# A change to a kernel

A Trainium2 kernel in raw Bass. Each change is traced through the code before it is run; then its result is given, and at the end why.

## The inputs

From the reference program:

~~~python
D_MODEL = 1024
BATCH = 1
SEQ = 1024
DEPTH = 1
A_HEADS = 4
A_QK_DIM = 64
A_WIDTH = A_HEADS * 2 * A_QK_DIM
Q_BLOCK = 128
N_BUCKETS = 32
MAX_DISTANCE = 128
B_HEADS = 4
B_HEAD_DIM = 64
B_WIDTH = B_HEADS * B_HEAD_DIM
B_DECAY_LORA = 64
B_AAA_LORA = 64
B_GATE_LORA = 128
B_LNX_EPS = 64e-5
C_GROUPS = 4
C_GROUP_DIM = 64
C_WIDTH = C_GROUPS * C_GROUP_DIM
CHUNK = 128
A_COLS = 3 * A_WIDTH
B_COLS = 3 * B_WIDTH + B_DECAY_LORA + B_AAA_LORA + B_GATE_LORA
C_COLS = 2 * C_WIDTH
IN_COLS = A_COLS + B_COLS + C_COLS
MIX_WIDTH = A_WIDTH + B_WIDTH + C_WIDTH
N_EXPERTS = 64
TOP_K = 8
N_GROUPS = 8
TOPK_GROUPS = 4
EXPERTS_PER_GROUP = N_EXPERTS // N_GROUPS
D_EXPERT = 256
D_SHARED = 256
ROUTED_SCALE = 2.5
EXPERT_BLOCK = 256
RMS_EPS = 1e-6
kernel_name = 'hybrid_diffattn_rwkv7_gmlp_moe_block'
~~~

The reference program's inputs, by name, type and shape:

~~~text
x: float32 [1, 1024, 1024]
c: float32 [1, 1024]
w_ada: float32 [1, 1024, 6144]
b_ada: float32 [1, 6144]
norm_pre_mix: float32 [1, 1024]
norm_post_mix: float32 [1, 1024]
norm_pre_ffn: float32 [1, 1024]
norm_post_ffn: float32 [1, 1024]
w_in: float32 [1, 1024, 3072]
w_out: float32 [1, 1024, 1024]
rel_bias_table: float32 [32, 4]
diff_lambda: float32 [1, 4, 64]
diff_subln: float32 [1, 128]
rwkv_mu: float32 [1, 1024]
rwkv_w0: float32 [1, 256]
rwkv_w2: float32 [1, 64, 256]
rwkv_a0: float32 [1, 256]
rwkv_a2: float32 [1, 64, 256]
rwkv_g2: float32 [1, 128, 256]
rwkv_k_k: float32 [1, 256]
rwkv_k_a: float32 [1, 256]
rwkv_r_k: float32 [1, 4, 64]
rwkv_lnx_g: float32 [1, 256]
rwkv_lnx_b: float32 [1, 256]
gmlp_ln_g: float32 [1, 256]
gmlp_ln_b: float32 [1, 256]
gmlp_w_s: float32 [1, 4, 128, 128]
gmlp_b_s: float32 [1, 4, 128]
router_w: float32 [1, 1024, 64]
router_bias: float32 [1, 64]
exp_w1: float32 [1, 64, 1024, 256]
exp_w3: float32 [1, 64, 1024, 256]
exp_w2: float32 [1, 64, 256, 1024]
shared_w1: float32 [1, 1024, 256]
shared_w3: float32 [1, 1024, 256]
shared_w2: float32 [1, 256, 1024]
~~~

## The kernel

This version passes the check below. Parts that the changes do not touch are left out, as marked.

~~~python
import concourse.bass as bass
from concourse import mybir
from contextlib import ExitStack
import math
import numpy as np
F32 = mybir.dt.float32
F32R = mybir.dt.float32r
ALU = mybir.AluOpType
ACT = mybir.ActivationFunctionType
AX = mybir.AxisListType
P = 128
D = 1024
S = 1024
NT = S // P
KC = D // P
BANK = 512
# ... lines 17 to 31 left out
class Steps:
    def __init__(self, eng, sem):
        self.eng, self.sem, self.n = eng, sem, 0
    def then(self, ins):
        self.n += 1
        ins.then_inc(self.sem, 1)
        self.eng.wait_ge(self.sem, self.n)
    def restart(self):
        self.eng.sem_inc(self.sem, 1)
        self.eng.sem_clear(self.sem)
        self.n = 0
def project(nc, io, dr, keep):
# ... lines 44 to 47 left out
    HALF = 2 * D
    GELU_AT = lambda t: 5 + 4 * t
    ADA_AT = [u for u in range(5, 6 * UNITS) if u % 5 in (0, 2, 4)][:2 * KC]
    with ExitStack() as ctx:
        sb = lambda n, s, dt=F32: ctx.enter_context(nc.sbuf_tensor(n, s, dt))
        spent = keep["spent"]
        def sem(n):
            spent.append(ctx.enter_context(nc.semaphore(n)))
            return spent[-1]
# ... lines 57 to 60 left out
        w_high = [sb(f"w_in_high{j}", [P, KC, BANK], F32R) for j in range(2)]
        w_low = [nc.alloc_sbuf_tensor_at(f"w_in_low{j}", [P, KC, BANK], F32R, offset=w_at + j * KC * BANK * 4) for j in range(2)]
        acc = [sb(f"ada_sum{j}", [P, HALF]) for j in range(2)]
# ... lines 64 to 69 left out
        scale, shift = sb("scale_col", [P, KC]), sb("shift_col", [P, KC])
        mod, modT = sb("mod_col", [P, 4 * KC]), sb("mod_rows", [4 * KC, P])
        xs, st = sb("x_stats", [P, 3, NT]), sb("z_stats", [P, 5])
# ... lines 73 to 81 left out
        ident, upper, eps = keep["ident"], keep["upper"], keep["eps"]
# ... lines 83 to 97 left out
        w_in = [[sem(f"w_in{j}_{i}") for i in range(4)] for j in range(2)]
# ... lines 99 to 107 left out
        act_step, dve_step = sem("act_step"), sem("dve_step")
# ... lines 109 to 114 left out
        block = ctx.enter_context(nc.Block())
        @block.sync
        def _(sp):
# ... lines 118 to 164 left out
            for h in range(AH):
                src = bass.AP(by_dist.tensor, h * P * 3 * P + P - 1, [[3 * P - 1, P], [1, 2 * P]])
                sp.dma_start(keep["bias"][:, h, :], src).then_inc(bias_in, 16)
# ... lines 168 to 173 left out
        def _(pool):
            def load_ada(n):
                if n >= 2:
                    pool.wait_ge(ada_sum, KC + n - 1)
                r = n % KC
                pool.dma_start(ada_slot[n % 2], io["w_ada"][0][r * P:(r + 1) * P, HALF * (1 + n // KC):HALF * (2 + n // KC)]).then_inc(slot_in[n % 2], 16)
            def add_prev(i):
                t = i % UNITS
                after = i if t == UNITS - 1 else i + 1
                for k in (i, after):
                    pool.wait_ge(own_out[k % 3], 16 * (k // 3 + 1))
                pool.wait_ge(pb_read, i + 1)
                n = P - 1 if t == UNITS - 1 else P
                pool.dma_start(dr["mixed"][t * P + 1:t * P + 1 + n, mixed_cols(i)], pb_prev[i % 5][0:n, :], accum_op=ALU.add).then_inc(prev_out[i % 5], 16)
            pool.wait_ge(x_mm, KC)
            load_ada(0)
            load_ada(1)
            for u in range(6 * UNITS):
                if 0 <= u - 10 < 2 * UNITS:
                    add_prev(u - 10)
                if u in ADA_AT[:-2]:
                    load_ada(ADA_AT.index(u) + 2)
            for j in range(5):
                pool.wait_ge(prev_out[j], 16 * len(range(j, 2 * UNITS, 5)))
        @block.scalar
        def _(act):
# ... lines 200 to 202 left out
            act.activation(e_col[:], e_col[:], ACT.Exp, scale=-1.0).then_inc(c_exp, 1)
# ... lines 204 to 206 left out
            for b in range(2):
# ... lines 208 to 212 left out
                act.activation(xs[:, 2, s], xs[:, 1, s], ACT.Exp, scale=-0.5).then_inc(x_rstd, 1)
                for k in range(KC):
# ... lines 215 to 218 left out
                    act.activation(hT[0][:, k, b * BANK:(b + 1) * BANK], at[:], ACT.Identity, scale=col, bias=add).then_inc(hT_high, 1)
                    if k % 2:
                        if b:
                            act.wait_ge(hT_low, k + 1)
                        act.activation(full[k // 2], at[:], ACT.Identity, scale=col, bias=add).then_inc(full_ready, 1)
# ... lines 224 to 251 left out
            for u in range(6 * UNITS):
# ... lines 253 to 259 left out
                if 0 <= t < NT and at == 0:
                    act.wait_ge(arg_ready, t + 1)
                    act.activation(zt[:], zt[:], ACT.Exp, scale=-1.0).then_inc(e_ready, 1)
                if 0 <= t < NT and at == 1:
# ... lines 264 to 266 left out
                    act.activation(st[:, 4:5], st[:, 3:4], ACT.Exp, scale=-0.5).then_inc(v_rstd, 1)
        @block.vector
        def _(dve):
# ... lines 270 to 299 left out
            stt(scale[:], scale[:], 1.0, cols[:, 48:56], ALU.add, ALU.mult).then_inc(mod_ready, 1)
            dve.wait_ge(mod_ready, 1)
            def low(g, i):
                dve.wait_ge(high_done, g * 4 + i + 1)
                tt(w_low[g % 2][:, pieces[i], :], w_raw[g % 2][:, pieces[i], :], w_high[g % 2][:, pieces[i], :], ALU.subtract).then_inc(low_done, 1)
# ... lines 305 to 328 left out
            def gelu(t):
# ... lines 330 to 336 left out
                ts(v, v, st[:, 1:2], None, ALU.add).then_inc(var_in, 1)
# ... lines 338 to 390 left out
            def bias_of(h):
                dve.wait_ge(bias_mm, h + 1)
                step.then(dve.tensor_copy(st[:, 0:1], ps_s[:, 0:1]))
                ts(bias_rows[:, h, :], ps_s[:, 0:3 * P], st[:, 0:1], None, ALU.subtract).then_inc(bias_rows_ready, 1)
# ... lines 395 to 407 left out
        def _(pe):
# ... lines 409 to 488 left out
def load_exp_and_ln(nc, act):
    act.add_instruction(mybir.InstLoadActFuncSet(act_func_set_id=EXP_AND_LN, name=nc.get_next_instruction_name(),
                                                 engine=mybir.EngineType.Activation))
def attend(nc, io, dr, keep):
    with ExitStack() as ctx:
        sb = lambda n, s: ctx.enter_context(nc.sbuf_tensor(n, s, F32))
        cleared, keep["spent"] = keep["spent"], []
        spent = keep["spent"]
        def sem(n):
            spent.append(ctx.enter_context(nc.semaphore(n)))
            return spent[-1]
        ident, qT, kT, v, bias = keep["ident"], keep["qT"], keep["kT"], keep["v"], keep["bias"]
# ... lines 501 to 506 left out
        junk = sb("squares", [P, P])
        st = [sb(f"soft_stats{b}", [P, 12]) for b in range(4)]
# ... lines 509 to 512 left out
        consts_in, lam_dot, lam_exp, dve_step, act_step = (sem(n) for n in (
# ... lines 514 to 523 left out
        block = ctx.enter_context(nc.Block())
        @block.gpsimd
        def _(pool):
            for s in cleared:
                pool.sem_clear(s)
        @block.sync
        def _(sp):
            sp.dma_start(lp[:], io["diff_lambda"].rearrange("l a b -> l (a b)").partition_broadcast(P)).then_inc(consts_in, 16)
            sp.dma_start(gain[:], io["diff_subln"][0:1, :].partition_broadcast(P)).then_inc(consts_in, 16)
            rwkv_constants(nc, io, dr, keep, sp)
            for c in range(NT):
                sp.dma_start(mixed[c][:], dr["mixed"][c * P:(c + 1) * P, :]).then_inc(mixed_in, 16)
            for i, (h, n) in enumerate(ITEMS):
                sp.wait_ge(o_ready, i + 1)
                sp.dma_start(dr["ymix"][n * P:(n + 1) * P, h * P:(h + 1) * P], o[i % 2][:]).then_inc(o_out[i % 2], 16)
            for b in range(2):
                sp.wait_ge(o_out[b], 16 * (N // 2))
            sp.wait_ge(mixed_in, 16 * NT)
        @block.scalar
        def _(act):
            load_exp_and_ln(nc, act)
            step = Steps(act, act_step)
            def exponentials(i):
                L = (ITEMS[i][1] + 1) * P
                act.wait_ge(s_max, i + 1)
                if i >= 2:
                    act.wait_ge(a_ready, i - 1)
                for m in range(2):
                    q = act.activation(p[i % 2][m][:, 0:L], ps_s[i % 2][:, m, 0:L], ACT.Exp, bias=st[i % 4][:, m:m + 1],
                                       accum_out=st[i % 4][:, 2 + m:3 + m])
                q.then_inc(s_exp, 1)
            def copy_half(i, x):
                a, z = halves(ITEMS[i][1])[x]
                act.wait_ge(t_mm, halves_to(i) + x + 1)
                if i >= 2:
                    act.wait_ge(o_mm, i - 1)
                act.copy(aT[i % 2][:, a:z, :], ps_t[:, 0:(z - a) * P].rearrange("p (a n) -> p a n", n=P)).then_inc(t_read, 1)
            def stats(i):
                s = st[i % 4]
                act.wait_ge(o_mm, i + 1)
                act.activation(s[:, 5:6], s[:, 2:3], ACT.Square, scale=math.sqrt(RMS_EPS))
                step.then(act.activation(junk[:], ps_o[:, 0:P], ACT.Square, accum_out=s[:, 8:9]))
                step.then(act.activation(s[:, 9:10], s[:, 8:9], ACT.Ln, scale=1.0 / P, bias=s[:, 5:6]))
                act.activation(s[:, 10:11], s[:, 9:10], ACT.Exp, scale=-0.5).then_inc(o_rstd, 1)
            for r in range(N + 3):
                if 2 <= r < N + 2:
                    copy_half(r - 2, 0)
                if r >= 3:
                    stats(r - 3)
                if 2 <= r < N + 2 and ITEMS[r - 2][1] >= 4:
                    copy_half(r - 2, 1)
                if r < N:
                    exponentials(r)
                if r == 0:
                    act.wait_ge(lam_dot, 1)
                    act.activation(lam[:, 2:4], lam[:, 0:2], ACT.Exp).then_inc(lam_exp, 1)
        @block.vector
        def _(dve):
            step = Steps(dve, dve_step)
# ... lines 583 to 585 left out
            def row_max(i):
# ... lines 587 to 593 left out
                step.then(tt(near, near, bias[:, h, 2 * P - w:2 * P].unsqueeze(1).to_broadcast([P, 2, w]), ALU.add))
                dve.tensor_reduce(st[i % 4][:, 0:2], ps_s[i % 2][:, :, 0:L], AX.X, ALU.max, negate=True).then_inc(s_max, 1)
# ... lines 596 to 605 left out
            def combine(i):
                L, s, a = (ITEMS[i][1] + 1) * P, st[i % 4], attn[i % 2]
# ... lines 608 to 613 left out
            def normed(i):
# ... lines 615 to 617 left out
                stt(o[i % 2][:], ps_o[:, 0:P], st[i % 4][:, 10:11], gain[:], ALU.mult, ALU.mult).then_inc(o_ready, 1)
# ... lines 619 to 627 left out
        @block.tensor
        def _(pe):
# ... lines 630 to 667 left out
SUB = P // 2
class Chunk:
    def __init__(self, sb, j):
# ... lines 671 to 681 left out
        self.ys, self.yq, self.yo = f("y", BW), f("y_sq", BW), f("y_out", BW)
# ... lines 683 to 693 left out
def rwkv(nc, io, dr, keep):
    HALF = math.exp(-0.5)
    with ExitStack() as ctx:
        sb = lambda n, s: ctx.enter_context(nc.sbuf_tensor(n, s, F32))
        cleared, keep["spent"] = keep["spent"], []
        spent = keep["spent"]
        def sem(n):
            spent.append(ctx.enter_context(nc.semaphore(n)))
            return spent[-1]
        bank = [ctx.enter_context(nc.psum_tensor(f"bank{n}", [P, BANK], F32)) for n in range(8)]
# ... lines 704 to 710 left out
        assert nc.sbuf_base <= MIXED_AT
        sb("p_mixed", [P, (MIXED_AT - nc.sbuf_base) // 4 + NT * B_COLS])
# ... lines 713 to 719 left out
        y_out = [sem(f"y_out{j}") for j in range(2)]
        dve_step, act_step, pool_step, w_out_in, ready = (sem(n) for n in ("rwkv_dve_step", "rwkv_act_step", "rwkv_pool_step", "w_out_in", "rwkv_ready"))
# ... lines 722 to 728 left out
        ta_mm, taT_ready, U_mm, U_ready, state_mm, state_ready, Y_mm, y_copy, y_var, y_rstd, y_ready = (sem(n) for n in (
            "ta_mm", "taT_ready", "U_mm", "U_ready", "state_mm", "state_ready", "Y_mm", "y_copy", "y_var", "y_rstd", "y_ready"))
# ... lines 731 to 742 left out
        sums = lambda e: adds(e)[:, 0:2 * SUB].rearrange("p (h n) -> p h n", h=2)
# ... lines 744 to 752 left out
        assert nc.sbuf_base <= YMIX_AT
        block = ctx.enter_context(nc.Block())
        @block.sync
        def _(sp):
            sp.wait_ge(keep["rwkv_in"], 16 * 14)
            sp.sem_inc(ready, 1)
            def store(c):
                sp.wait_ge(y_ready, c + 1)
                sp.dma_start(dr["ymix"][c * P:(c + 1) * P, AW:AW + BW], chunk[c % 2].yo[:]).then_inc(y_out[c % 2], 16)
            sp.dma_start(keep["w_out"][:], io["w_out"][0].rearrange("(k p) n -> p k n", p=P)).then_inc(w_out_in, 16)
            for c in range(NT - 2):
                store(c)
            for t in range(2):
                sp.wait_ge(y_out[t], 16)
                sp.dma_start(keep["ymix_first"][t][:], dr["ymix"][t * P:(t + 1) * P, :]).then_inc(keep["ym_in"][t], 16)
            for c in range(NT - 2, NT):
                store(c)
            sp.wait_ge(w_out_in, 16)
            for j in range(2):
                sp.wait_ge(y_out[j], 16 * NT // 2)
        @block.gpsimd
        def _(pool):
            step = Steps(pool, pool_step)
            tt = pool.tensor_tensor
            for s in cleared:
                pool.sem_clear(s)
            pool.wait_ge(ready, 1)
            def diag(c):
                w = chunk[c % 2]
                pool.wait_ge(masked, c + 1)
                tt(w.DT[:], w.gm[:, :, 0, :], mb(2), ALU.mult).then_inc(DT_ready, 1)
            def bonus_product(c):
                w = chunk[c % 2]
                pool.wait_ge(operands, c + 1)
                step.then(tt(w.rk[:], mixed[c][:, 0:BW], w.k2[:], ALU.mult))
                tt(w.rk[:], w.rk[:], r_k[:], ALU.mult).then_inc(rk_ready, 1)
            def bonus_value(c):
                w = chunk[c % 2]
                pool.wait_ge(bonus, c + 1)
                if c >= 2:
                    pool.wait_ge(y_ready, c - 1)
                pool.wait_ge(g_ready, c + 1)
                step.then(tt(h3(w.vb[:]), h3(mixed[c][:, 2 * BW:3 * BW]), bc(stat[c % 4][:, 4, :]), ALU.mult))
                step.then(tt(w.vb[:], w.vb[:], lnx_b[:], ALU.add))
                step.then(tt(w.vb[:], w.vb[:], gate[c % 6][:], ALU.mult))
                tt(gate[c % 6][:], gate[c % 6][:], lnx_g[:], ALU.mult).then_inc(vb_ready, 1)
            for c in range(-1, NT):
                if here(c + 1):
                    bonus_product(c + 1)
                    diag(c + 1)
                if here(c):
                    bonus_value(c)
        @block.scalar
        def _(act):
            load_exp_and_ln(nc, act)
            step = Steps(act, act_step)
            def sigmoid(x, done):
                step.then(act.activation(x, x, ACT.Exp, scale=-1.0))
                step.then(act.activation(x, x, ACT.Ln, bias=one[:]))
                act.activation(x, x, ACT.Exp, scale=-1.0).then_inc(done, 1)
# ... lines 813 to 825 left out
            def decay(c):
# ... lines 827 to 829 left out
                act.activation(w.dec[:, 0, :], bank[4][:, 0:BW], ACT.Exp)
                act.activation(w.dec[:, 1, :], bank[4][:, 0:BW], ACT.Exp, scale=-1.0)
                act.activation(w.dec[:, 2, :], w.cx[:], ACT.Exp)
                act.activation(fact[c % 3][:], bank[5][:, 0:4], ACT.Exp).then_inc(decays, 1)
            def kk_norm(c):
                s = stat[c % 4]
                act.wait_ge(kk_ss, c + 1)
                step.then(act.activation(s[:, 1, :], s[:, 0, :], ACT.Ln))
                act.activation(s[:, 2, :], s[:, 1, :], ACT.Exp, scale=-0.5).then_inc(kk_rstd, 1)
# ... lines 839 to 843 left out
            def copy_y(c):
                act.wait_ge(Y_mm, c + 1)
                if c >= 2:
                    act.wait_ge(y_ready, c - 1)
                act.copy(chunk[c % 2].ys[:], bank[7][:, 0:BW]).then_inc(y_copy, 1)
            def kk_square(c):
                w = chunk[c % 2]
                act.wait_ge(kk_ready, c + 1)
                act.activation(w.kk_sq[:], w.kk[:], ACT.Square).then_inc(kk_squared, 1)
            def y_square(c):
                w = chunk[c % 2]
                act.wait_ge(y_centred, c + 1)
                act.activation(w.yq[:], w.ys[:], ACT.Square).then_inc(y_squared, 1)
# ... lines 857 to 865 left out
            def y_norm(c):
                s = stat[c % 4]
                act.wait_ge(y_var, c + 1)
                step.then(act.activation(s[:, 6, :], s[:, 5, :], ACT.Ln, scale=1.0 / BD, bias=keep["eps"][:, 2:3]))
                act.activation(s[:, 7, :], s[:, 6, :], ACT.Exp, scale=-0.5).then_inc(y_rstd, 1)
# ... lines 871 to 877 left out
            def copy_gate(c):
                act.wait_ge(lora_mm, c + 1)
                if c >= 6:
                    act.wait_ge(y_ready, c - 5)
# ... lines 882 to 887 left out
            def wa_sigmoid(c, part):
                x = chunk[c % 2].wa[:]
                if part == 0:
                    act.wait_ge(wa_ready, c + 1)
                    step.then(act.activation(x, x, ACT.Exp, scale=-1.0))
                    step.then(act.activation(x, x, ACT.Ln, bias=one[:]))
                else:
                    act.activation(x, x, ACT.Exp, scale=-1.0).then_inc(wa_sig, 1)
# ... lines 896 to 944 left out
        @block.vector
        def _(dve):
            step = Steps(dve, dve_step)
# ... lines 948 to 956 left out
            def add(c, k, e):
                w = chunk[c % 2]
                dst, src = (w.inv[:, heads(e), :], sums(e)) if k < 4 else (rhs_half(w, e), rhs_sums(e))
# ... lines 960 to 1056 left out
            def y_final(c):
# ... lines 1058 to 1062 left out
                if c >= 2:
                    dve.wait_ge(y_out[c % 2], c // 2 * 16)
                tt(w.yo[:], w.ys[:], w.vb[:], ALU.add).then_inc(y_ready, 1)
# ... lines 1066 to 1121 left out
        @block.tensor
        def _(pe):
# ... lines 1124 to 1337 left out
E, F, TOP_K, NG, TOPK_GROUPS = 64, 256, 8, 8, 4
# ... lines 1339 to 1343 left out
SLOTS, PREFETCHED = 4, 2
# ... lines 1345 to 1349 left out
class RouteLane:
    def __init__(self, sb, bank, j):
        f = lambda n, *s: sb(f"{n}{j}", [P, *s])
        self.t0, self.t1, self.p0, self.p1 = bank[4 * j:4 * j + 4]
        self.ym, self.x, self.x2, self.h2, self.ysh = (f(n, D) for n in ("ymix_tile", "x_in", "x2_tile", "h2_tile", "y_shared"))
        self.yT, self.h2T = f("ymixT", KC, P), f("h2T", KC, P)
        self.sq = f("squares", D)
        self.st = f("norm_stats", 8)
# ... lines 1358 to 1364 left out
def norm_route(nc, io, dr, keep):
    with ExitStack() as ctx:
        sb = lambda n, s, dt=F32: ctx.enter_context(nc.sbuf_tensor(n, s, dt))
        sem = lambda n: ctx.enter_context(nc.semaphore(n))
        cleared = keep["spent"]
        bank = [ctx.enter_context(nc.psum_tensor(f"rbank{n}", [P, BANK], F32)) for n in range(8)]
# ... lines 1371 to 1374 left out
        post, scale, shift = sb("post_scale", [P, D]), sb("scale2", [P, D]), sb("shift2", [P, D])
        e_bias = sb("router_bias", [P, E])
        ones, strict, before = sb("ones", [P, P]), sb("strict", [P, P]), sb("group_before", [P, NG, NG])
        ids, list_at = sb("ids", [P, NT]), sb("list_at", [P, E])
        lane = [RouteLane(sb, bank, 0)]
        assert nc.sbuf_base + 3 * D * 4 == YMIX_AT
        lane.append(RouteLane(sb, bank, 1))
        a, b = lane
        a.ym, b.ym, b.x, b.x2, b.h2, b.ysh = b.h2, b.ysh, b.ym, b.x, a.ym, b.x2
        thr, iota_b, slot_step, iota_c, empty = sb("thresholds", [E, 8]), sb("iota_b", [P, NB]), sb("slot_step", [E, P]), sb("iota_c", [P, 1]), sb("empty_row", [P, 1])
        cnt, more, nblk, end, ind, nbc = sb("counts", [E, 1]), sb("more", [E, 8]), sb("n_blocks", [E, 1]), sb("end", [E, 1]), sb("ended", [E, NB]), sb("nbc", [E, P])
# ... lines 1386 to 1388 left out
        consts_in, weights_in, zero_done, zero_out, dve_step, act_step = (sem(n) for n in (
# ... lines 1390 to 1405 left out
        block = ctx.enter_context(nc.Block())
        @block.sync
        def _(sp):
# ... lines 1409 to 1412 left out
            for dst, src in ((post[:], row_of(2)), (scale[:], row_of(4)), (shift[:], row_of(3)),
# ... lines 1414 to 1417 left out
                             (slot_step[:], io["c_slot_step"]), (iota_c[:], io["c_iota_c"]), (empty[:], io["c_empty"])):
# ... lines 1419 to 1428 left out
            sp.dma_start(dr["acc"][S:S + P, :], lane[0].ysh[:]).then_inc(zero_out, 16)
# ... lines 1430 to 1433 left out
            for r in range(-1, NT + 2):
# ... lines 1435 to 1437 left out
                if r + 1 < NT:
                    t = r + 1
                    sp.wait_ge(x2_done, t + 1)
                    sp.dma_start(dr["x2"][rows(t), :], lane[t % 2].x2[:]).then_inc(x2_out[t % 2], 16)
# ... lines 1442 to 1445 left out
                if r >= 2:
                    t = r - 2
                    sp.wait_ge(ysh_done, 2 * t + 2)
                    sp.dma_start(dr["acc"][rows(t), :], lane[t % 2].ysh[:]).then_inc(acc_out[t % 2], 16)
# ... lines 1450 to 1452 left out
        @block.gpsimd
        def _(pool):
            flat = dr["lists"].rearrange("r (n a) -> (r n) a", a=1)
            for s in cleared:
                pool.sem_clear(s)
            pool.wait_ge(lists_in, 16)
            pool.wait_ge(consts_in, 16 * 14)
            for t in range(NT):
                w = lane[t % 2]
                pool.wait_ge(pos_done, t + 1)
                pool.dma_start(dr["h2"][rows(t), D:], w.wt[:]).then_inc(W_out[t % 2], 16)
                for n in range(TOP_K):
                    pool.indirect_dma_start(flat, bass.IndirectOffsetOnAxis(ap=w.dest[:, n:n + 1], axis=0), ids[:, t:t + 1], None).then_inc(lists_out[t % 2], 16)
            pool.wait_ge(row_ready, 1)
            for j in range(2):
                pool.wait_ge(lists_out[j], nth(NT) * TOP_K)
            pool.indirect_dma_start(list_rows[:], None, dr["lists"], bass.IndirectOffsetOnAxis(ap=row[:], axis=0)).then_inc(rows_in, 16)
            pool.wait_ge(proj_mm, NT)
            for j in range(2):
                pool.wait_ge(W_out[j], nth(NT))
                pool.wait_ge(h2_out[j], nth(NT))
            for n in range(3):
                pool.wait_ge(idx_ready, n + 1)
                pool.indirect_dma_start(keep["xg"][n][:], None, dr["h2"], bass.IndirectOffsetOnAxis(ap=idx[n][:], axis=0),
                                         bounds_check=S - 1, oob_is_err=False).then_inc(keep["xg_in"][n], 16)
        @block.scalar
        def _(act):
            load_exp_and_ln(nc, act)
            step = Steps(act, act_step)
            eps = keep["eps"][:, 0:1]
# ... lines 1483 to 1489 left out
            def y_norm(t):
                w = lane[t % 2]
                act.wait_ge(proj_mm, t + 1)
                act.activation(w.sq[:, 0:BANK], w.p0[:], ACT.Square, accum_out=w.st[:, 0:1])
                act.activation(w.sq[:, BANK:], w.p1[:], ACT.Square, accum_out=w.st[:, 1:2]).then_inc(sq_done, 1)
                act.wait_ge(ss_done, t + 1)
                step.then(act.activation(w.st[:, 3:4], w.st[:, 2:3], ACT.Ln, scale=1.0 / D, bias=eps))
                act.activation(w.st[:, 4:5], w.st[:, 3:4], ACT.Exp, scale=-0.5).then_inc(rstd_done, 1)
            def x_norm(t):
                w = lane[t % 2]
                act.wait_ge(x2_done, t + 1)
                step.then(act.activation(w.sq[:], w.x2[:], ACT.Square, accum_out=w.st[:, 5:6]))
                step.then(act.activation(w.st[:, 6:7], w.st[:, 5:6], ACT.Ln, scale=1.0 / D, bias=eps))
                act.activation(w.st[:, 7:8], w.st[:, 6:7], ACT.Exp, scale=-0.5).then_inc(rstd2_done, 1)
# ... lines 1504 to 1510 left out
            def shared_sig(t):
                w = lane[t % 2]
                act.wait_ge(arg_done, t + 1)
                step.then(act.activation(w.sg[:], w.sg[:], ACT.Exp, scale=-1.0))
                step.then(act.activation(w.sg[:], w.sg[:], ACT.Ln, bias=ones[:, 0:1]))
                act.activation(w.sg[:], w.sg[:], ACT.Exp, scale=-1.0).then_inc(sig_done, 1)
            def score_exp(t):
                w = lane[t % 2]
                act.wait_ge(logit_done, t + 1)
                act.activation(w.sc[:], w.sc[:], ACT.Exp, scale=-1.0).then_inc(exp_done, 1)
# ... lines 1521 to 1546 left out
        @block.vector
        def _(dve):
            step = Steps(dve, dve_step)
# ... lines 1550 to 1552 left out
            def x_rows(t):
                w = lane[t % 2]
                dve.wait_ge(sq_done, t + 1)
                tt(w.st[:, 2:3], w.st[:, 0:1], w.st[:, 1:2], ALU.add).then_inc(ss_done, 1)
# ... lines 1557 to 1561 left out
                stt(w.x2[:, 0:BANK], w.p0[:], w.st[:, 4:5], post[:, 0:BANK], ALU.mult, ALU.mult)
                stt(w.x2[:, BANK:], w.p1[:], w.st[:, 4:5], post[:, BANK:], ALU.mult, ALU.mult).then_inc(xn_done, 1)
                dve.wait_ge(xn_done, t + 1)
                dve.wait_ge(x_in[t % 2], nth(t) + 16)
                tt(w.x2[:], w.x2[:], w.x[:], ALU.add).then_inc(x2_done, 1)
            def h_scaled(t):
# ... lines 1568 to 1572 left out
                step.then(stt(w.h2[:], w.x2[:], w.st[:, 7:8], scale[:], ALU.mult, ALU.mult))
# ... lines 1574 to 1693 left out
        @block.tensor
        def _(pe):
# ... lines 1696 to 1770 left out
            for r in range(NT + 2):
# ... lines 1772 to 1801 left out
                    pe.wait_ge(rows_in, 16)
                    pe.transpose(ps_c[:, 0:P], list_rows[:], ident[:]).then_inc(rows_T, 1)
                if r >= 2:
                    transpose_act(r - 2)
                if r == NT:
                    pe.wait_ge(sched_sums, 1)
# ... lines 1808 to 1814 stand in the diff
        sb = lambda n, s, dt=F32: ctx.enter_context(nc.sbuf_tensor(n, s, dt))
        sem = lambda n: ctx.enter_context(nc.semaphore(n))
        pt = lambda n: ctx.enter_context(nc.psum_tensor(n, [P, BANK], F32))
        ident, tab, lists = keep["ident"], keep["tab"], keep["list_ids"]
        raw = keep["w_experts"]
# ... lines 1820 to 1829 left out
        assert nc.sbuf_base <= XG_AT
        sb("gathered", [P, (XG_AT - nc.sbuf_base) // 4 + 4 * DE])
# ... lines 1832 to 1841 left out
        w13_ready, w2_ready, dve_step = sem("w13_ready"), sem("w2_ready"), sem("e_dve_step")
        w_high, w_low, x_low = sem("w_high"), sem("w_low"), sem("x_low")
        aT_high, d_high, d_low = sem("aT_high"), sem("w2_high"), sem("w2_low")
        xg_in, idx_ready = keep["xg_in"], keep["idx_ready"]
        x_mm, x_copied, xw_ready, up_mm, silu_done, act_ready, at_mm, aT_ready, dn_mm, y_ready, y_out, y_free = (
# ... lines 1847 to 1852 stand in the diff
        def entry(eng, which, n, hi):
            return eng.value_load(tab[0:1, which, bass.ds(n, 1)], min_val=0, max_val=hi)
        @block.sync
        def _(sp):
            def load(e, s, turn, after):
                if after is not None:
                    sp.wait_ge(w_low, sp.value_load(tab[0:1, 3, bass.ds(after, 1)], min_val=4, max_val=4 * BLOCKS))
                if after is not None or s >= PREFETCHED:
                    load_up(sp, io, keep, e, s)
                if after is not None or s:
                    before = (s - 1) % SLOTS
                    sp.wait_ge(w2_in[before], turn * 32 + (32 if s else 0))
                    sp.sem_inc(w2_ready, 1)
                if after is not None:
                    sp.wait_ge(dn_mm, sp.value_load(tab[0:1, 2, bass.ds(after, 1)], min_val=1, max_val=BLOCKS) + 1)
                if after is not None or s >= PREFETCHED:
                    load_down(sp, io, keep, e, s)
                sp.wait_ge(w13_in[s], turn * 128 + 128)
                sp.sem_inc(w13_ready, 1)
            for s in range(SLOTS):
                load(s, s, 0, None)
            with sp.Fori(1, E // SLOTS) as i:
                for s in range(SLOTS):
                    load(i * SLOTS + s, s, i, i * SLOTS + s - SLOTS)
            sp.wait_ge(w2_in[SLOTS - 1], E // SLOTS * 32)
            sp.sem_inc(w2_ready, 1)
            for half in range(2):
                sp.wait_ge(w_low, sp.value_load(tab[0:1, 3, E - SLOTS + 1 + half:E - SLOTS + 2 + half], min_val=4, max_val=4 * BLOCKS))
                for t in range(4 * half, 4 * half + 4):
# ... lines 1882 to 1887 stand in the diff
            pool.sem_inc(y_free, 3)
            def gather(n, j):
                pool.wait_ge(idx_ready, n + 1)
                pool.sem_inc(held, 1)
                pool.indirect_dma_start(xg[j][:], None, dr["h2"], bass.IndirectOffsetOnAxis(ap=idx[j][:], axis=0),
                                         bounds_check=S - 1, oob_is_err=False).then_inc(xg_in[j], 16)
            for j in range(2):
                pool.wait_ge(acc_out[j], 8 * NT)
            with pool.Fori(0, TURNS) as i:
                with pool.If(nb > i * 4):
                    for j in range(4):
                        b = i * 4 + j
                        pool.wait_ge(x_mm, b + 1)
                        pool.wait_ge(xw_ready, b + 1)
                        gather(b + 3, (j + 3) % 4)
                        pool.wait_ge(y_ready, b + 2)
                        pool.wait_ge(idx_ready, b + 5)
                        pool.sem_inc(held, 1)
                        pool.wait_ge(y_out, b * 16)
                        pool.sem_inc(y_free, 1)
                        pool.indirect_dma_start(dr["acc"], bass.IndirectOffsetOnAxis(ap=sidx[j][:], axis=0), y[j % 2][:], None,
                                                bounds_check=S - 1, oob_is_err=False, compute_op=ALU.add).then_inc(y_out, 16)
            pool.wait_ge(y_out, (nb + 3) // 4 * 64)
        @block.scalar
        def _(act):
            nb = n_blocks(act)
            act.sem_inc(y_ready, 1)
# ... lines 1915 to 1918 left out
            def split(n, par, pieces):
                e, w = entry(act, 0, n, E - 1), entry(act, 1, n, SLOTS - 1)
# ... lines 1921 to 1923 left out
            def down_operands(n):
                act.wait_ge(at_mm, n + 1)
                act.copy(aT_s[0][:], ps_a[1][:, 0:P]).then_inc(aT_high, 1)
                e, w = entry(act, 0, n, E - 1), entry(act, 1, n, SLOTS - 1)
# ... lines 1928 to 1941 left out
            with act.Fori(0, TURNS) as i:
                with act.If(nb > i * 4):
                    for j in range(4):
# ... lines 1945 to 1947 left out
                        act.wait_ge(act_ready, b + 1)
                        silu(b + 1)
                        x_copy(b + 2)
                        split(b + 3, (j + 1) % 2, PIECES[:2])
                        act.wait_ge(y_free, b + 3)
# ... lines 1953 to 1958 stand in the diff
            nb = n_blocks(dve)
            def index(n, j):
                dve.tensor_copy(idx[j][:], lists[:, bass.ds(n, 1)]).then_inc(idx_ready, 1)
            def split_rest(n, par, pieces):
                w = entry(dve, 1, n, SLOTS - 1)
                for m in pieces:
                    which, k = PIECES[m]
                    dve.wait_ge(w_high, n * 4 + m + 1)
                    dve.tensor_tensor(w13_s[par][1][:, which, k], w13[:, bass.ds(w, 1), which, k].squeeze(1),
                                      w13_s[par][0][:, which, k], ALU.subtract).then_inc(w_low, 1)
            def down_rest(n):
                w = entry(dve, 1, n, SLOTS - 1)
# ... lines 1971 to 1990 left out
            with dve.Fori(0, TURNS) as i:
                with dve.If(nb > i * 4):
                    for j in range(4):
                        b = i * 4 + j
                        dve.wait_ge(at_mm, b + 1)
                        dve.wait_ge(dn_mm, b + 1)
# ... lines 1997 to 1999 left out
                        step.then(dve.tensor_copy(sidx[j][:], idx[j][:]))
                        index(b + 4, j)
                        split_rest(b + 2, j % 2, (0, 1))
                        down_rest(b)
                        split_rest(b + 2, j % 2, (2, 3))
# ... lines 2005 to 2010 stand in the diff
            pe.sem_inc(dn_mm, 1)
            def x_transpose(n, j, turn):
                pe.wait_ge(xg_in[j], turn * 16 + 16)
                for k in range(KC):
                    q = pe.transpose(ps_x[k // 4][:, (k % 4) * P:(k % 4 + 1) * P], xg[j][:, 0:D].rearrange("p (c k) -> p k c", k=KC)[:, k, :], ident[:])
                q.then_inc(x_mm, 1)
            def up(n, par):
                pe.wait_ge(w_low, n * 4 + 4)
# ... lines 2019 to 2027 left out
            with pe.Fori(0, TURNS) as i:
                with pe.If(nb > i * 4):
                    for j in range(4):
# ... lines 2031 to 2037 left out
                        e, w = entry(pe, 0, b, E - 1), entry(pe, 1, b, SLOTS - 1)
                        pe.wait_ge(w2_ready, e + 1)
                        pe.wait_ge(aT_ready, b + 1)
                        pe.wait_ge(y_ready, b + 1)
# ... lines 2042 to 2047 left out
                        q.then_inc(dn_mm, 1)
def load_up(eng, io, keep, e, s):
    w13 = keep["w_experts"][:, s, 0:2 * KC * F].rearrange("p (a k f) -> p a k f", a=2, k=KC)
    for which, name in enumerate(("exp_w1", "exp_w3")):
        view = io[name][0].rearrange("e (p k) f -> e p k f", p=P)[bass.ds(e, 1)].squeeze(0)
        for quarter in range(4):
            k = slice(quarter * KC // 4, (quarter + 1) * KC // 4)
            eng.dma_start(w13[:, which, k], view[:, k, :]).then_inc(keep["w13_in"][s], 16)
def load_down(eng, io, keep, e, s):
    w2 = keep["w_experts"][:, s, 2 * KC * F:].rearrange("p (k d) -> p k d", k=FC)
# ... lines 2058 to 2106 stand in the diff
    large = exact + (np.log(nf / exact) / math.log(MAX_DISTANCE / exact) * (N_BUCKETS - exact)).astype(np.int32)
    return np.where(n < exact, n, np.minimum(large, N_BUCKETS - 1))
def constants():
    s, t = np.arange(P)[:, None], np.arange(P)[None, :]
    f = lambda x: np.ascontiguousarray(x, dtype=np.float32)
    dist = 2 * P - 1 - np.arange(3 * P)
    onehot = np.zeros((N_BUCKETS + 1, 3 * P), np.float32)
    onehot[np.where(dist >= 0, t5_buckets(np.maximum(dist, 0)), N_BUCKETS), np.arange(3 * P)] = 1
# ... lines 2115 to 2117 left out
    block = s // 16 == t // 16
    masks = [lower & block, half & lower & ~block, upper & block, s == t]
    return {
# ... lines 2121 to 2123 left out
        "c_mask4": f(np.stack([sub(half & x) for x in (upper, s <= t, upper, s <= t)], 1)),
        "c_masks": f(np.stack([sub(x) for x in masks], 1)),
        "c_cum": f(-math.exp(-0.5) * (half & (s <= t))),
        "c_ones": f(np.ones((P, P))),
        "c_strict": f(upper),
# ... lines 2129 to 2135 stand in the diff
        "c_empty": f(S + np.arange(P)[:, None]),
        "c_lists": f(np.broadcast_to(S + np.arange(P)[None, :], (E * LISTS + 1, P))),
        "c_list_at": f(np.arange(E)[None, :] * S + 1),
        "c_halves": f(-math.exp(-0.5) * np.concatenate([s < SUB, s >= SUB], 1)),
    }
def build(nc, io, out, dr):
    with ExitStack() as ctx:
        sb = lambda n, s: ctx.enter_context(nc.sbuf_tensor(n, s, F32))
        keep = {"spent": [], "ident": sb("ident", [P, P]), "upper": sb("upper", [P, P]), "eps": sb("eps", [P, 4])}
        consts_in = ctx.enter_context(nc.semaphore("masks_in"))
        eps_done = ctx.enter_context(nc.semaphore("eps_done"))
        with nc.Block() as block:
            @block.sync
            def _(sp):
                sp.dma_start(keep["ident"][:], io["c_ident"]).then_inc(consts_in, 16)
                sp.dma_start(keep["upper"][:], io["c_upper"]).then_inc(consts_in, 16)
                sp.wait_ge(consts_in, 32)
            @block.vector
            def _(dve):
                dve.memset(keep["eps"][:, 0:1], RMS_EPS)
                dve.memset(keep["eps"][:, 1:2], LN_EPS)
                dve.memset(keep["eps"][:, 2:3], 64e-5).then_inc(eps_done, 1)
                dve.wait_ge(eps_done, 1)
        with ExitStack() as qkv:
            for n, s in (("qT", [P, AH, S]), ("kT", [P, AH, S]), ("v", [P, NT, AW])):
                keep[n] = qkv.enter_context(nc.sbuf_tensor(n, s, F32))
            keep["bias"] = nc.alloc_sbuf_tensor_at("bias", [P, AH, 2 * P], F32, offset=BIAS_AT)
            project(nc, io, dr, keep)
            keep["rwkv_in"] = ctx.enter_context(nc.semaphore("rwkv_in"))
            at, keep["rwkv"] = RWKV_AT, {}
            for n, s in (("wa0", [P, 2 * BW]), ("k_k", [P, BW]), ("k_a", [P, BW]), ("r_k", [P, BW]), ("lnx_g", [P, BW]),
                         ("lnx_b", [P, BW]), ("wa2", [P, 2 * BW]), ("g2", [P, BW]), ("mask4", [P, 4, SUB]), ("masks", [P, 4, SUB]), ("cum_m", [P, P]),
                         ("halves_m", [P, 2])):
                keep["rwkv"][n] = nc.alloc_sbuf_tensor_at(n, s, F32, offset=at)
                at += 4 * math.prod(s[1:])
            keep["mixed"] = [nc.alloc_sbuf_tensor_at(f"p_mixed{j}", [P, B_COLS], F32, offset=MIXED_AT + j * B_COLS * 4) for j in range(NT)]
# ... lines 2172 to 2174 left out
        keep["tab"] = ctx.enter_context(nc.sbuf_tensor("tab", [1, 4, NB], mybir.dt.int32))
        keep["ym_in"] = [ctx.enter_context(nc.semaphore(f"ymix_in{j}")) for j in range(2)]
        keep["ymix_first"] = [nc.alloc_sbuf_tensor_at(f"ymix_first{j}", [P, D], F32, offset=YMIX_AT + j * D * 4) for j in range(2)]
        keep["idx_ready"] = ctx.enter_context(nc.semaphore("idx_ready"))
        keep["idx"] = [ctx.enter_context(nc.sbuf_tensor(f"idx{j}", [P, 1], mybir.dt.int32)) for j in range(4)]
        keep["xg_in"], keep["acc_out"] = ([ctx.enter_context(nc.semaphore(f"{n}{j}")) for j in range(m)] for n, m in (("xg_in", 4), ("acc_out", 2)))
        keep["xg"] = [nc.alloc_sbuf_tensor_at(f"gathered{j}", [P, D + E], F32, offset=XG_AT + j * (D + E) * 4) for j in range(4)]
        for n in ("w13_in", "w2_in"):
            keep[n] = [ctx.enter_context(nc.semaphore(f"{n}{s}")) for s in range(SLOTS)]
        keep["w_out"] = nc.alloc_sbuf_tensor_at("w_out", [P, KC, D], F32, offset=W_OUT_AT)
        rwkv(nc, io, dr, keep)
        keep["post_in"], keep["x2_in"] = ctx.enter_context(nc.semaphore("post_in")), [ctx.enter_context(nc.semaphore(f"x2_kept_in{n}")) for n in range(2)]
        slots_at = (nc.sbuf_base + 31) // 32 * 32
        keep["w_experts"] = nc.alloc_sbuf_tensor_at("w_experts", [P, SLOTS, 3 * KC * F], F32, offset=slots_at)
        with nc.sbuf_tensor("w_prefetched", [P, PREFETCHED, 3 * KC * F], F32):
            norm_route(nc, io, dr, keep)
# ... lines 2191 to 2198 stand in the diff
        'rwkv_g2', 'rwkv_k_k', 'rwkv_k_a', 'rwkv_r_k', 'rwkv_lnx_g', 'rwkv_lnx_b', 'gmlp_ln_g', 'gmlp_ln_b', 'gmlp_w_s', 'gmlp_b_s',
        'router_w', 'router_bias', 'exp_w1', 'exp_w3', 'exp_w2', 'shared_w1', 'shared_w3', 'shared_w2']
def kernel(**inputs):
    import concourse.bacc as bacc
    from concourse.bass_utils import run_bass_kernel_spmd
    nc = bacc.Bacc("TRN2", target_bir_lowering=False, num_devices=1)
    arrays, io = {}, {}
    for name, a in [(n, np.ascontiguousarray(inputs[n])) for n in _INS] + list(constants().items()):
        arrays[f"in_{name}"] = a
        io[name] = nc.dram_tensor(f"in_{name}", a.shape, mybir.dt.from_np(a.dtype), kind="ExternalInput").ap()
    out = nc.dram_tensor("out_x", (1, S, D), F32, kind="ExternalOutput").ap()
    dr = {
        "rows": nc.dram_tensor("rows", (1, 6 * D), F32).ap(),
        "mixed": nc.dram_tensor("mixed", (S, B_COLS), F32).ap(),
        "bias_by_dist": nc.dram_tensor("bias_by_dist", (AH, P, 3 * P), F32).ap(),
        "x2": nc.dram_tensor("x2", (S, D), F32).ap(),
        "h2": nc.dram_tensor("h2", (S + P, D + E), F32).ap(),
        "lists": nc.dram_tensor("lists", (E * LISTS + 1, P), F32).ap(),
        "acc": nc.dram_tensor("acc", (S + P, D), F32).ap(),
        "ymix": nc.dram_tensor("ymix", (S, D), F32).ap(),
# ... lines 2219 to 2222 left out
~~~

## The check

Each version is built for the chip and then run in the instruction-level simulator with its race detector on. The run must end, and the outputs must be finite and agree with the reference within bounds. A version can fail by a data race, a semaphore race, a deadlock, NaN or inf, wrong values, a read of memory that it has not written, or a refusal by the build. The simulator fills memory that was never written with NaN and refuses most reads of bytes that still belong to an earlier tile.

## Change 1, to the kernel above

~~~diff
--- before.py
+++ after.py
@@ -1808,7 +1808,7 @@
                     mm(ps_b[0:E, 0:1], upper[0:E, 0:E], nblk[:], start=True, stop=True).then_inc(sched_mm, 1)
                 if r >= 2:
                     down(r - 2)
-def experts(nc, io, dr, keep):
+def experts(nc, io, dr, keep, out):
     I32 = mybir.dt.int32
     DE = D + E
     with ExitStack() as ctx:
@@ -1847,6 +1847,13 @@
             sem(n) for n in ("x_mm", "x_copied", "xw_ready", "up_mm", "silu_done", "act_ready",
                              "at_mm", "aT_ready", "dn_mm", "y_ready", "e_y_out", "e_y_free"))
         TURNS = (BLOCKS + 3) // 4
+        post, x2 = keep["post2"], [keep["x2"][t // 4][:, t % 4, :] for t in range(NT)]
+        acc_tile = [nc.alloc_sbuf_tensor_at(f"acc_tile{t}", [P, D], F32, offset=keep["acc_at"][t]) for t in range(NT)]
+        acc_post = [nc.alloc_sbuf_tensor_at(f"acc_post{t}", [P, D], F32, offset=keep["spare_at"] + t * D * 4) for t in range(NT)]
+        squares = [nc.alloc_sbuf_tensor_at(f"acc_squares{n}", [P, D], F32, offset=keep["spare_at"] + (NT + n) * D * 4) for n in range(2)]
+        f_st = nc.alloc_sbuf_tensor_at("f_stats", [P, NT, 3], F32, offset=keep["acc_at"][NT])
+        f_step, acc_in = sem("f_act_step"), [sem(f"acc_in{t}") for t in range(NT)]
+        f_rstd, posted, sums, outs = sem("f_rstd"), sem("f_posted"), sem("f_sums"), sem("f_out")
         block = ctx.enter_context(nc.Block())
         def n_blocks(eng):
             return eng.value_load(tab[0:1, 2, E - 1:E], min_val=E, max_val=BLOCKS)
@@ -1882,6 +1889,13 @@
                     sp.dma_start(keep["x2"][half][:, t % 4, :], dr["x2"][t * P:(t + 1) * P, :]).then_inc(keep["x2_in"][half], 16)
             sp.wait_ge(dn_mm, sp.value_load(tab[0:1, 2, E - SLOTS + 1:E - SLOTS + 2], min_val=1, max_val=BLOCKS) + 1)
             sp.dma_start(keep["post2"][:], dr["rows"][:, 5 * D:6 * D].partition_broadcast(P)).then_inc(keep["post_in"], 16)
+            sp.wait_ge(y_out, n_blocks(sp) * 16)
+            for t in range(NT):
+                sp.dma_start(acc_tile[t][:], dr["acc"][t * P:(t + 1) * P, :]).then_inc(acc_in[t], 16)
+            for t in range(NT):
+                sp.wait_ge(sums, t + 1)
+                sp.dma_start(out[0][t * P:(t + 1) * P, :], x2[t]).then_inc(outs, 16)
+            sp.wait_ge(outs, 16 * NT)
         @block.gpsimd
         def _(pool):
             nb = n_blocks(pool)
@@ -1953,6 +1967,14 @@
                         act.wait_ge(dn_mm, b + 2)
                         act.copy(y[j % 2][:, 0:BANK], ps_y[0][:])
                         act.copy(y[j % 2][:, BANK:], ps_y[1][:]).then_inc(y_ready, 1)
+            load_exp_and_ln(nc, act)
+            f_after = Steps(act, f_step)
+            act.wait_ge(dn_mm, (nb + 3) // 4 * 4 + 1)
+            for t in range(NT):
+                act.wait_ge(acc_in[t], 16)
+                f_after.then(act.activation(squares[t % 2][:], acc_tile[t][:], ACT.Square, accum_out=f_st[:, t, 0:1]))
+                f_after.then(act.activation(f_st[:, t, 1:2], f_st[:, t, 0:1], ACT.Ln, scale=1.0 / D, bias=keep["eps"][:, 0:1]))
+                act.activation(f_st[:, t, 2:3], f_st[:, t, 1:2], ACT.Exp, scale=-0.5).then_inc(f_rstd, 1)
         @block.vector
         def _(dve):
             step = Steps(dve, dve_step)
@@ -2005,6 +2027,19 @@
                         activate(b + 1, (j + 1) % 4)
                         x_rest(b + 2, (j + 2) % 4)
                     step.restart()
+            dve.wait_ge(dn_mm, (nb + 3) // 4 * 4 + 1)
+            dve.wait_ge(keep["post_in"], 16)
+            def times_post(t):
+                dve.wait_ge(acc_in[t], 16)
+                dve.tensor_tensor(acc_post[t][:], acc_tile[t][:], post[:], ALU.mult).then_inc(posted, 1)
+            times_post(0)
+            for t in range(NT):
+                if t + 1 < NT:
+                    times_post(t + 1)
+                dve.wait_ge(keep["x2_in"][t // 4], 64)
+                dve.wait_ge(posted, t + 1)
+                dve.wait_ge(f_rstd, t + 1)
+                dve.scalar_tensor_tensor(x2[t], acc_post[t][:], f_st[:, t, 2:3], x2[t], ALU.mult, ALU.add).then_inc(sums, 1)
         @block.tensor
         def _(pe):
             nb = n_blocks(pe)
@@ -2058,49 +2093,6 @@
     view = io["exp_w2"][0].rearrange("e (p k) d -> e p k d", p=P)[bass.ds(e, 1)].squeeze(0)
     for half in range(FC):
         eng.dma_start(w2[:, half], view[:, half, :]).then_inc(keep["w2_in"][s], 16)
-def finish(nc, io, dr, keep, out):
-    with ExitStack() as ctx:
-        sb = lambda n, s: ctx.enter_context(nc.sbuf_tensor(n, s, F32))
-        sem = lambda n: ctx.enter_context(nc.semaphore(n))
-        post = keep["post2"]
-        a, ap = [sb(f"acc_tile{t}", [P, D]) for t in range(NT)], [sb(f"acc_post{t}", [P, D]) for t in range(NT)]
-        x2 = [keep["x2"][t // 4][:, t % 4, :] for t in range(NT)]
-        junk, st = [sb(f"sq2{j}", [P, D]) for j in range(2)], sb("f_stats", [P, NT, 3])
-        act_step = sem("f_act_step")
-        acc_in = [sem(f"acc_in{t}") for t in range(NT)]
-        rstd, posted, sums, outs = sem("f_rstd"), sem("f_posted"), sem("f_sums"), sem("f_out")
-        block = ctx.enter_context(nc.Block())
-        @block.sync
-        def _(sp):
-            for t in range(NT):
-                sp.dma_start(a[t][:], dr["acc"][t * P:(t + 1) * P, :]).then_inc(acc_in[t], 16)
-            for t in range(NT):
-                sp.wait_ge(sums, t + 1)
-                sp.dma_start(out[0][t * P:(t + 1) * P, :], x2[t]).then_inc(outs, 16)
-            sp.wait_ge(outs, 16 * NT)
-        @block.scalar
-        def _(act):
-            load_exp_and_ln(nc, act)
-            step = Steps(act, act_step)
-            for t in range(NT):
-                act.wait_ge(acc_in[t], 16)
-                step.then(act.activation(junk[t % 2][:], a[t][:], ACT.Square, accum_out=st[:, t, 0:1]))
-                step.then(act.activation(st[:, t, 1:2], st[:, t, 0:1], ACT.Ln, scale=1.0 / D, bias=keep["eps"][:, 0:1]))
-                act.activation(st[:, t, 2:3], st[:, t, 1:2], ACT.Exp, scale=-0.5).then_inc(rstd, 1)
-        @block.vector
-        def _(dve):
-            dve.wait_ge(keep["post_in"], 16)
-            def times_post(t):
-                dve.wait_ge(acc_in[t], 16)
-                dve.tensor_tensor(ap[t][:], a[t][:], post[:], ALU.mult).then_inc(posted, 1)
-            times_post(0)
-            for t in range(NT):
-                if t + 1 < NT:
-                    times_post(t + 1)
-                dve.wait_ge(keep["x2_in"][t // 4], 64)
-                dve.wait_ge(posted, t + 1)
-                dve.wait_ge(rstd, t + 1)
-                dve.scalar_tensor_tensor(x2[t], ap[t][:], st[:, t, 2:3], x2[t], ALU.mult, ALU.add).then_inc(sums, 1)
 def t5_buckets(n):
     exact = N_BUCKETS // 2
     nf = np.maximum(n, 1).astype(np.float32)
@@ -2129,7 +2121,7 @@
         "c_before": f(np.broadcast_to(np.tril(np.ones((NG, NG)), -1), (P, NG, NG))),
         "c_thresholds": f(np.broadcast_to([-1] + [P * n for n in range(1, S // P)], (E, 8))),
         "c_iota_b": f(np.arange(NB)[None, :]),
-        "c_slot_step": f(np.broadcast_to([[(e + 1) % SLOTS - e % SLOTS] for e in range(E)], (E, P))),
+        "c_slot_step": f(np.broadcast_to([[min(e + 1, E - 1) % SLOTS - e % SLOTS] for e in range(E)], (E, P))),
         "c_iota_p": f(np.arange(P)[None, :]),
         "c_ids": f(np.arange(NT)[None, :] * P + np.arange(P)[:, None]),
         "c_iota_c": f(np.arange(P)[:, None]),
@@ -2191,8 +2183,9 @@
         with nc.sbuf_tensor("w_slots", [P, SLOTS, 3 * KC * F], F32):
             keep["post2"] = nc.alloc_sbuf_tensor_at("post2", [P, D], F32, offset=slots_at + (3 * KC + 2 * KC) * F * 4)
             keep["x2"] = [nc.alloc_sbuf_tensor_at(f"x2_kept{half}", [P, 4, D], F32, offset=slots_at + (1 + half) * 3 * KC * F * 4) for half in range(2)]
-            experts(nc, io, dr, keep)
-            finish(nc, io, dr, keep, out)
+            keep["acc_at"] = [slots_at + n * D * 4 for n in (0, 1, 2, 3, 4, 5, 11, 16, 17)]
+            keep["spare_at"] = (nc.sbuf_base + 31) // 32 * 32
+            experts(nc, io, dr, keep, out)
 DUMP = ["rows", "mixed", "ymix", "x2", "h2", "acc", "out_x"]
 _INS = ['x', 'c', 'w_ada', 'b_ada', 'norm_pre_mix', 'norm_post_mix', 'norm_pre_ffn', 'norm_post_ffn',
         'w_in', 'w_out', 'rel_bias_table', 'diff_lambda', 'diff_subln', 'rwkv_mu', 'rwkv_w0', 'rwkv_w2', 'rwkv_a0', 'rwkv_a2',
~~~

### Trace

1. The hunks in order.
 - `experts` gains `out`.
 - New aliases are placed by `alloc_sbuf_tensor_at`: `acc_tile`, `acc_post`, `squares`, `f_stats`. Thirteen semaphores are added.
 - SP waits on `y_out`, loads `acc`, and stores the output.
 - ACT gets the norm chain after its loop.
 - DVE gets `times_post` and the final sum after its loop.
 - `finish` and its block boundary go.
 - `c_slot_step` changes for e = 63.
 - `build` sets `acc_at` and `spare_at`.

2. Slot geometry. One slot is 3*8*256*4 = 24576 bytes, or six units of D*4 = 4096. Slot 0 is units 0..5, slot 1 is 6..11, slot 2 is 12..17 and slot 3 is 18..23. `post2` sits at 40*256*4 = 40960, unit 10. The `x2` halves sit at units 6..9 and 12..15. The list (0,1,2,3,4,5,11,16,17) touches none of these, and unit 17 holds the 96 bytes of `f_stats`. The new loads never enter slot 3.

3. Are slots 0..2 still read when `acc_tile` is loaded? SP waits for `y_out` at nb*16. Scatter b first waits for `y_out` at b*16, so the scatters run one at a time and nb*16 means that blocks 0..nb-1 have landed. Scatter b also waits for `y_ready` at b+2. With the initial increment, that is the ACT copy of block b, which follows `dn_mm` at b+2. The real blocks have therefore consumed their weights. The padded blocks remain.

4. Slot index of a padded block. The old steps over 64 ended experts sum to 64%4 - 0 = 0, so padding used slot 0. The new ones telescope to 63%4 = 3, with step 3-3 = 0 for e = 63. Expert 63's own blocks sum steps 0..62 and also give 3. `entry(..., SLOTS - 1)` allows 3. Look-ahead reads past nb thus use slot 3, which nobody overwrites. This closes the question about the weight slots.

5. Do padded scatters collide with the `acc` loads in DRAM? For nb = 81, say, the loop runs to B = 84 and scatters 81..83 are not ordered with SP's loads. The constants fill empty lists with S + p. With `bounds_check=S - 1, oob_is_err=False` such rows are dropped, while SP reads only rows 0..1023. The row selection for padded blocks is in left-out lines, but the printed constants give no touched row in common.

6. Semaphores. `acc_in[t]` receives one DMA of 16 each. `outs` is awaited only at its total of 128. `f_rstd`, `posted` and `sums` each have one producer counted t+1. The ACT `Steps` object uses its own `f_step`. `y_out` only rises, so SP's wait cannot be satisfied by a partial sum of two scatters. `finish` allocated thirteen semaphores after those of `experts`, the same number as now added there.

7. Operands. `scalar_tensor_tensor` reads `acc_post`, the [P,1] statistic and `x2`, all starting at partition 0 in SBUF. The statistic is guarded by `f_rstd`, the product by `posted`, and `x2` by `x2_in` at 64. `post` is guarded by `post_in` at 16. `squares[t % 2]` is never read and is written by ACT alone. ACT's Square, Ln and Exp chain is stepped; the Trainium skill reports stale reads of a ScalarE accumulator output used as the next op's `scale` with no semaphore between, and here `f_after.then` supplies a wait after each accumulator output.

8. Space for `acc_post`. `spare_at` is `nc.sbuf_base` rounded up, taken before `experts` allocates. Its `sb` tensors therefore begin at that same base. `acc_post` takes 32768 bytes and `squares` 8192, so the first 40960 bytes of the working tensors of `experts` are aliased. In the old version the block end stood between the two uses. Now individual waits must order them.

9. PE readers of the aliased bytes. DVE waits for `dn_mm` at (nb+3)//4*4+1. With B = 84 that is 85, the initial 1 plus 84 downs. Matmuls complete in program order, so PE reads ahead of the last down are finished. ACT has the same wait. PE is closed.

10. ACT writers of the aliased bytes. In its last trip, j = 3 and b = B-1 = 83, ACT runs `silu(84)`, `x_copy(85)`, `split(86, 0, PIECES[:2])`, then waits for `y_free` and `dn_mm` at 85, and copies `y[1]`. Is each write ordered before DVE's first `acc_post` write? In the same trip DVE runs `split_rest(85, ...)`, `activate(84, ...)` and `x_rest(85, ...)`. Printed `split_rest` waits for `w_high` only for n = 85. Nothing printed makes DVE wait for the pieces of n = 86. PE's down of block 83 waits for `y_ready` at 84, which is the copy of block 82, ahead of `split(86)` in ACT's stream. So `dn_mm` = 85 does not cover `split(86)` or the ACT copy of block 83.

11. Does `acc_in[0]` close that gap? If nb = B it does: `y_out` at nb*16 includes the scatter of block B-1, which waits for the last ACT copy, and ACT is strict FIFO. If nb = 81, SP is released by the scatter of block 80, and `acc_in[0]` can be complete long before ACT's trip for block 83. Then DVE writes `acc_post[0]` with only `dn_mm` = 85 behind it. The edge depends on nb being a multiple of four, and the inputs do not print nb. With at least one block per expert and 8192 assignments over 64 experts at 128 rows, nb exceeds 64 by a routing-dependent amount.

12. Does the overlap hit those destinations? The declarations of `w13_s` and `y` are left out. `w13_s` by its printed indices has two parities and a high and low part of 2*8*256*4 = 16384 bytes each, 65536 in all. It is the largest working set, so a 40960-byte prefix probably meets it. If it is declared first, `split(86, 0, ...)` writes the high part of parity 0, just where `acc_post[0]` starts. The placement remains unprinted.

13. Ranking. Deadlock finds no cycle: SP waits on pool scatters that do not need SP's later work, and the stores follow `sums`. Stale values in slots are closed by step 4. The riskiest access is DVE's `acc_post[0]` write at `spare_at`, guarded against ACT's look-ahead split and last `y` copy only when nb is a multiple of four. The forecast is a data race on the aliased SBUF, with real uncertainty from the hidden layout and block count.

Verdict before the run: it fails with a data race (chance of passing: 47 in 100).

### Result

The version failed with a data race.

~~~text
RaceCondition: Single-core race (core 0)
WRITE(acc_post0_9957) without proper synchronization with prior op WRITE(w13_high0) which is Activation instruction #1986, but this WRITE is only synchronized with Activation instructions through #1985.
Prior Instruction I-11194 : ACT TensorCopy out=[dt.float32r@w13_high0_set:[[4096, 128], [1, 1024]]] in=[dt.float32@w_experts_7927_set:R[Activation_tmp_11199][[24576, 128], [1, 1024]]]  update:S[w_high]++1
Current Instruction I-12012 : DVE TensorTensor wait:S[acc_in0]>=16 out=[dt.float32@acc_post0_9957_set:[[1024, 128], [1, 1024]]] in=[dt.float32@acc_tile0_9949_set:[[1024, 128], [1, 1024]], dt.float32@post2_9946_set:[[1024, 128], [1, 1024]]] op=AluOpType.mult  update:S[f_posted]++1
~~~

## Why change 1 failed

Another version passed the same check. Against the failing version:

~~~diff
--- before.py
+++ after.py
@@ -1969,7 +1969,7 @@
                         act.copy(y[j % 2][:, BANK:], ps_y[1][:]).then_inc(y_ready, 1)
             load_exp_and_ln(nc, act)
             f_after = Steps(act, f_step)
-            act.wait_ge(dn_mm, (nb + 3) // 4 * 4 + 1)
+            act.wait_ge(w_low, (nb + 3) // 4 * 16 + 8)
             for t in range(NT):
                 act.wait_ge(acc_in[t], 16)
                 f_after.then(act.activation(squares[t % 2][:], acc_tile[t][:], ACT.Square, accum_out=f_st[:, t, 0:1]))
@@ -2027,7 +2027,7 @@
                         activate(b + 1, (j + 1) % 4)
                         x_rest(b + 2, (j + 2) % 4)
                     step.restart()
-            dve.wait_ge(dn_mm, (nb + 3) // 4 * 4 + 1)
+            dve.wait_ge(y_ready, (nb + 3) // 4 * 4 + 1)
             dve.wait_ge(keep["post_in"], 16)
             def times_post(t):
                 dve.wait_ge(acc_in[t], 16)
~~~

The new aliases let the tail of `experts` reuse its own working bytes: `acc_post[0]` starts at `spare_at`, taken from `nc.sbuf_base` before the tensors of `experts` are allocated, and the message shows it meeting `w13_high0`. Let B = (nb+3)//4*4. In the last trip ACT runs `split(b + 3, (j + 1) % 2, PIECES[:2])`, block B+2, parity 0. DVE's last `split_rest` takes n = B+1, so it never waits for those pieces. Of ACT's `y` copies, `dn_mm` at B+1 needs only those up to `y_ready` at B, the copy of block B-2, which ACT issues before this split. #1986 is likely the first of these pieces, with #1985 the `x_copy` before it. `acc_in` covers it only if nb = B, so nb was likely no multiple of four.

`finish` was a separate block, whose boundary ordered this before.

DVE's new wait, `y_ready` at B+1 (one initial plus B copies), covers ACT's last copy, which follows the split; that copy waited for `dn_mm` at B+1, so PE stays covered. It cures the pair. ACT's new wait, `w_low` at 4B+8, covers DVE's last `split_rest` before ACT writes `squares`; whether `squares` meets bytes that it uses rests on left-out declarations, so that mirror hazard is inferred, not run.

The rule that unsynchronised engines race comes from the message and the Trainium skill's architecture page. A chip could be harmed: a late split would overwrite `acc_post[0]`.

The trace in hindsight. The forecast was right. Step 10 decided it: `split(86, 0, ...)` follows everything that DVE waits for, and `dn_mm` = 85 does not reach it. No step's conclusion is false, but step 6 gives a wrong reason: a semaphore that only rises can still be met by partial sums, and what rules them out is that scatter b waits for `y_out` at b*16, as step 3 says. Step 11's recount holds: the scatter of block B-1 waits for `y_ready` at B+1, so the gap needs nb below B. Its nb = 81 was an assumption, and the failure makes an nb that is no multiple of four likely. Step 12 guessed the layout from left-out declarations; the message settles the overlap, and its row of 4096 elements gives the 16384 bytes. Step 9 says "ACT has the same wait" and closes PE, but no step tests DVE's last `split_rest` writes against ACT's `squares`. Step 10 also named the last `y` copy; the passing version orders it by DVE's `y_ready` wait.

To carry over. When a following block is merged into a software-pipelined one and reuses its buffers, find each engine's last look-ahead write to those bytes and check that the waits ahead of the first reuse cover it, including when the real block count stops short of the padded trips.
